# A change to a kernel

A Trainium2 kernel in raw Bass. Each change is traced through the code before it is run; then its result is given, and at the end why.

## The inputs

From the reference program:

~~~python
D_MODEL = 1024
BATCH = 1
SEQ = 512
DEPTH = 2
HEAD_DIM = 64
N_HEADS = 16
DIL_WINDOWS = (128, 512, 2048)
DIL_RATES = (1, 4, 16)
N_DIL = 3
N_KV_HEADS = 2
CMP_STRIDE = 16
CMP_LEN = 32
CMP_HIDDEN = 128
SEL_BLOCK = 64
N_SELECT = 16
SLIDE_WINDOW = 512
D_FF = 2816
Q_BLOCK = 128
ROPE_THETA = 10000.0
EPS = 1e-6
DEPTH_2 = 1
D_MIX = D_MODEL
D_LRU = D_MIX // 2
D_CONV = D_MIX - D_LRU
LRU_HEADS = 8
LRU_HEAD_DIM = D_LRU // LRU_HEADS
LRU_CONV_WIDTH = 4
LRU_C = 8.0
LRU_A_MIN = 0.9
LRU_A_MAX = 0.999
CONV_GROUPS = 8
CONV_GROUP_DIM = D_CONV // CONV_GROUPS
CONF_KERNEL = 31
PEER_HEADS = 8
PEER_N_KEYS = 128
PEER_N_EXPERTS = PEER_N_KEYS ** 2
PEER_D_QUERY = 256
PEER_HALF = PEER_D_QUERY // 2
PEER_TOPK = 16
PEER_BLOCK = 128
_drawn_inputs = setup_inputs
def setup_inputs(seed=0):
    out = dict(first_inputs(seed))
    for name, value in second_inputs(seed + 1).items():
        if name != "x":
            out[name + "_2"] = value
    return out
def setup_inputs(seed=0):
    import zlib
    import numpy as np
    out = dict(_drawn_inputs(seed))
    spreads = {}
    factors = {'a_q_gain': 6.881,
     'a_k_gain': 7.149,
     'kv_norm_g': 4.644,
     'kv_k_gain': 8.0,
     'b_q_gain': 8.0,
     'lru_b_rg_2': 36.591,
     'lru_b_ig_2': 7.661,
     'conf_norm_g_2': 13.964,
     'conf_norm_b_2': 15.289,
     'beta_lru_2': 17.473,
     'beta_conv_2': 18.682,
     'ffn_norm_g_2': 15.642,
     'final_norm_g_2': 8.694,
     'mix_norm_g_2': 2.744}
    for name, (base, spread) in spreads.items():
        noise = np.random.default_rng([zlib.crc32(name.encode()), seed]).standard_normal(out[name].shape)
        drawn = base * np.exp(spread * noise) if base else spread * noise
        out[name] = __import__('jax').numpy.asarray(drawn.astype(out[name].dtype))
    for name, factor in factors.items():
        out[name] = (out[name] * factor).astype(out[name].dtype)
    return out
~~~

## The kernel

This version passes the check below. Parts that the changes do not touch are left out, as marked.

~~~python
import concourse.bass as bass
import numpy as np
from concourse import mybir
from contextlib import ExitStack
F32 = mybir.dt.float32
F32R = mybir.dt.float32r
BF16 = mybir.dt.bfloat16
U32 = mybir.dt.uint32
ALU = mybir.AluOpType
ACT = mybir.ActivationFunctionType
AX = mybir.AxisListType
P = 128
T = 512
D = 1024
KT = D // P
DFF = 2816
FT = DFF // P
HD = 64
NH = 16
NEG = -1.0e30
EPS = 1e-6
SLAB = 2048
NB = T // P
# ... lines 24 to 39 left out
def scratch(k, ctx, name, shape, dt=F32):
    k.made += 1
    return ctx.enter_context(k.nc.sbuf_tensor(f"{name}_{k.made}", shape, dt))
def signals(k, ctx, prefix, names):
    made = {n: ctx.enter_context(k.nc.semaphore(prefix + n)) for n in names}
    ctx.callback(lambda: [k.nc.gpsimd.sem_clear(sem) for sem in made.values()])
    return made
def two_step(eng, count, body, start=0):
# ... lines 48 to 57 left out
def load_slab(k, sp, i, c):
    if isinstance(i, int) and i * 2 + c >= N_SLABS:
        return
    sp.wait_ge(k.raw_free, 2 * i + c + 1)
    sp.dma_start(k.raw[:, c % 2, :], k.w_dram[bass.ds(2 * i + c, 1), :, :].rearrange("a p n -> (a p) n"),
                 ).then_inc(k.raw_in[c % 2], 16)
# ... lines 64 to 94 left out
    def __init__(self, k, ctx, base, ring=ADA_RING):
# ... lines 96 to 116 left out
        k, ve = self.k, self.k.nc.vector
# ... lines 118 to 122 left out
        k, ve = self.k, self.k.nc.vector
        ve.wait_ge(self.s["used"], 16 * i + 8 * half + 8 + self.ring)
        at = bass.ds(16 * i + 8 * (half + self.base), KT)
# ... lines 126 to 129 left out
        k, ve = self.k, self.k.nc.vector
# ... lines 131 to 148 left out
        par_in, const, ones = signals(k, ctx, "init_", ("par_in", "const", "ones")).values()
# ... lines 150 to 208 left out
        last = k.nc.tensor.matmul(bank(k, SUM_BANK, 1, b), ring[:, n % 2, b * P:(b + 1) * P], k.ones[:, 0:1],
                                  start=n == 0 and b == 0, stop=n == KT - 1 and b == NB - 1)
# ... lines 211 to 217 left out
    V = k.nc.vector
# ... lines 219 to 225 left out
        last = k.nc.tensor.matmul(bank(k, rb, P, b * P), k.r4[:, 1, b:b + 1].to_broadcast([P, P]), k.ident[:],
                                  start=True, stop=True)
# ... lines 228 to 235 left out
def norm_low(k, ve, stage, gain, shift, rb, permuted=False, between=None):
    V = k.nc.vector
    ve.wait_ge(k.n["r"], k.heads + 1)
    def scaled(t):
        if t > 1:
            ve.wait_ge(k.n["lo"], KT * k.heads + t - 1)
        src, r, dst = k.h[:, t, :], bank(k, rb), stage[:, t % 2, :]
        if permuted:
            src = src.rearrange("p (m r) -> p r m", r=4)
            r = r.rearrange("p (m r) -> p r m", r=4)
            dst = dst.rearrange("p (r m) -> p r m", r=4)
        V.scalar_tensor_tensor(dst, src, gain[:, t:t + 1], r, ALU.mult, ALU.mult).then_inc(k.n["scaled"], 1)
# ... lines 248 to 258 left out
def stage_ffn(k, name, norm, gate, d=None, ada_base=None):
# ... lines 260 to 394 left out
def bank(k, b, n=T, at=0):
    return k.ps[:, b * T + at:b * T + at + n]
def heads(ap, n=8):
    return ap.rearrange("p (h d) -> p h d", h=n)
def over_heads(ap, n=8):
    return ap.unsqueeze(1).to_broadcast([P, n, ap.shape[1]])
def rope_mul(V, t, a, b, cos, sin):
    V.tensor_tensor(a, t, over_heads(cos), ALU.mult)
    V.tensor_tensor(b[:, :, 0:32], t[:, :, 32:64], over_heads(sin[:, 0:32]), ALU.mult)
    return V.tensor_tensor(b[:, :, 32:64], t[:, :, 0:32], over_heads(sin[:, 32:64]), ALU.mult)
# ... lines 405 to 408 left out
        def sb(name, shape, dt=F32):
            return scratch(k, ctx, name, shape, dt)
        sq, t, a, b = (sb("dp_" + n, [P, T]) for n in ("sq", "t", "a", "b"))
        rot = sb("dp_rot", [P, NB, T])
        ss = sb("dp_ss", [P, 8])
        rinv = sb("dp_rinv", [P, 8])
        rope, gains = sb("dp_rope", [P, NB, 2, HD]), sb("dp_gains", [P, 6, HD])
        tab = sb("dp_tab", [P, NB, 2, HD])
        s = signals(k, ctx, "dp_", ("const", "proj", "sq", "var", "std", "chain", "freed", "rot", "tr", "trc", "tab", "kept"))
        blk = ctx.enter_context(nc.Block(no_gpsimd_drain=True))
        def wait_proj(eng, g, c, r):
            if r < NB - 1:
                eng.wait_ge(s["proj"], 9 * g + 3 * c + r + 1)
            else:
                eng.wait_ge(k.slab_used, 6 * g + f + 2 * c + 1 + 3)
# ... lines 424 to 435 left out
            pe.sem_inc(s["tr"], 4)
# ... lines 437 to 472 left out
            act.sem_inc(s["trc"], 4)
# ... lines 474 to 493 left out
            ve.sem_inc(s["freed"], 4)
# ... lines 495 to 519 left out
                        V.tensor_scalar(ss[:], ss[:], 1.0 / HD, EPS, ALU.mult, ALU.add).then_inc(s["var"], 1)
# ... lines 521 to 533 left out
def stage_attend_dilated(k, d, hf, qkT, vt, mask):
    nc = k.nc
    with ExitStack() as ctx:
        def sb(name, shape, dt=F32):
            return scratch(k, ctx, name, shape, dt)
        W = 6 * P
        qs = sb("da_q", [P, 2, 3, T])
        sm = sb("da_sm", [P, 2, W])
# ... lines 542 to 548 left out
        def queries(h2, hp):
            rows = slice(HD * h2, HD * h2 + HD)
            return rows, qkT[rows, 0, :, bass.ds(hp, 1), :].rearrange("p g a t -> p g (a t)")
        @blk.gpsimd
        def _(gp):
            nc.gpsimd.memset(qs[HD:P, 0], 0.0).then_inc(s["zero"], 1)
            nc.gpsimd.memset(qs[0:HD, 1], 0.0).then_inc(s["zero"], 1)
            gp.sem_inc(s["staged"], 2)
            with gp.Fori(1, 4) as hp:
                for h2 in range(2):
                    gp.wait_ge(s["scores"], 8 * hp + 4 * (h2 + 1))
                    rows, src = queries(h2, hp)
                    nc.gpsimd.tensor_copy(qs[rows, h2, :, :], src).then_inc(s["staged"], 1)
        @blk.tensor
        def _(pe):
            pe.sem_inc(s["scores"], 8)
            pe.sem_inc(s["tr"], 4)
# ... lines 566 to 569 left out
            with pe.Fori(0, 4) as hp:
                def scores(v):
                    h2, rq = divmod(v, NB)
                    pe.wait_ge(s["staged"], 2 * hp + h2 + 1)
                    pe.wait_ge(s["masked"], 8 * hp + v + 1)
                    for g in range(3):
                        kT = qkT[:, 1, g, bass.ds(hp, 1), :].rearrange("p a t -> p (a t)")
                        if g > 0:
                            kT = qkT[:, 1, g, bass.ds(hp, 1), rq * P:(rq + 1) * P].rearrange("p a t -> p (a t)")
                        at, n = (0, T) if g == 0 else (T + (g - 1) * P, P)
                        last = nc.tensor.matmul(k.ps[:, sp0(v) + at:sp0(v) + at + n], qs[:, h2, g, rq * P:(rq + 1) * P],
                                                kT, start=True, stop=True)
                    last.then_inc(s["scores"], 1)
# ... lines 583 to 590 left out
                def values(v):
                    h2, rq = divmod(v, NB)
                    pe.wait_ge(s["ptc"], 16 * hp + 2 * v + 4)
                    pe.wait_ge(s["o"], 8 * hp + v + 3)
                    for j in range(6):
                        g, r = (0, j) if j < 4 else (j - 3, rq)
                        last = nc.tensor.matmul(bank(k, 6 + v % 2, HD), pt[:, v % 2, j * P:(j + 1) * P],
                                                vt[:, g, r, bass.ds(hp * P + h2 * HD, HD)], start=j == 0, stop=j == 5)
                    last.then_inc(s["pv"], 1)
# ... lines 600 to 608 left out
        def _(act):
            act.sem_inc(s["ptc"], 2)
            rows, src = queries(1, 0)
            nc.scalar.activation(qs[rows, 1, :, :], src, ACT.Copy).then_inc(s["first1"], 1)
            with act.Fori(0, 4) as hp:
                def exps(v):
                    act.wait_ge(s["masked"], 8 * hp + v + 3)
                    act.wait_ge(s["o"], 8 * hp + v + 1)
                    nc.scalar.activation(sm[:, v % 2, :], sm[:, v % 2, :], ACT.Exp, scale=HD ** -0.5,
                                         bias=st[:, v % 4, 2:3], accum_out=st[:, v % 4, 3:4]).then_inc(s["exp"], 1)
# ... lines 619 to 630 left out
        def _(ve):
# ... lines 632 to 634 left out
            rows, src = queries(0, 0)
# ... lines 636 to 641 left out
                    ve.sem_inc(s["turn"], 1)
# ... lines 643 to 748 left out
def stage_shared_kv(k, d, mod):
    nc = k.nc
    f = FIRST["wkv"]
    NC = 31
    with ExitStack() as ctx:
        def sb(name, shape, dt=F32):
            return scratch(k, ctx, name, shape, dt)
# ... lines 756 to 760 left out
        rope, gains = sb("kv_rope", [P, NB, 2, HD]), sb("kv_gains", [P, 3, HD])
        sq, t, a, b, rot = (sb("kv_" + n, [P, NB, 2, HD]) for n in ("sq", "t", "a", "b", "rot"))
        st = sb("kv_st", [P, 2, 8])
        kT, vn = sb("nsa_kT", [HD, 2, 2, T]), sb("nsa_v", [P, 2, NB, P])
# ... lines 765 to 867 left out
        def _(ve):
# ... lines 869 to 873 left out
            for i in range(2):
                for part in range(2):
                    for odd in range(2):
                        for h in range(2):
                            src = slice(HD * h, HD * h + HD)
# ... lines 879 to 884 left out
            def norm(c, rows, squares, source, dest, stat, gain):
                ve.wait_ge(s["sq"], c)
                V.tensor_reduce(stat[0], squares, AX.X, ALU.add).then_inc(s["red"], 1)
                ve.wait_ge(s["red"], c)
                V.tensor_scalar(stat[0], stat[0], 1.0 / HD, EPS, ALU.mult, ALU.add).then_inc(s["var"], 1)
# ... lines 890 to 900 left out
            for c in (1, 2):
# ... lines 902 to 904 left out
                V.tensor_copy(vn[:, c - 1, :, :], tok(P, P)).then_inc(s["freed"], 1)
                ve.wait_ge(s["gn"], c)
                both = lambda ap: ap.unsqueeze(2).to_broadcast([P, NB, 2, ap.shape[2]])
                V.tensor_tensor(a[:], t[:], both(rope[:, :, 0, :]), ALU.mult)
                V.tensor_tensor(b[:, :, :, 0:32], t[:, :, :, 32:64], both(rope[:, :, 1, 0:32]), ALU.mult)
                V.tensor_tensor(b[:, :, :, 32:64], t[:, :, :, 0:32], both(rope[:, :, 1, 32:64]), ALU.mult)\
                    .then_inc(s["mul"], 1)
                ve.wait_ge(s["mul"], c)
                if c == 2:
                    ve.wait_ge(s["tr"], 1)
                V.tensor_tensor(rot[:], a[:], b[:], ALU.add).then_inc(s["rot"], 1)
                if c == 1:
                    split_lo(k, 0, f + 3)
            norm(3, NC, sq[0:NC, 0], k2, t[0:NC, 0], (st[0:NC, 0, 0:2], st[0:NC, 1, 0:2]),
# ... lines 919 to 925 stand in the diff
        def sb(name, shape, dt=F32):
# ... lines 927 to 943 stand in the diff
            blocks = vz[:, HD:HD + 16 * P].rearrange("p (n a d) -> p n a d", a=2, d=HD)
# ... lines 945 to 954 stand in the diff
            nc.gpsimd.memset(vcb[:], 0.0).then_inc(s["zero"], 1)
            nc.gpsimd.memset(vz[:, 0:16 * P].rearrange("p (n a d) -> p n a d", a=2, d=HD)[:, :, 0, :], 0.0).then_inc(s["zero"], 1)
            nc.gpsimd.memset(vz[:, 16 * P:16 * P + HD], 0.0).then_inc(s["zero"], 1)
        @blk.tensor
        def _(pe):
            def transposes(c):
                for r in range(NB):
                    pe.wait_ge(s["q"], 4 * c + r + 1)
                    for i in range(2):
                        n = 8 * c + 2 * r + i
                        if n >= 4:
                            pe.wait_ge(s["trc"], n - 3)
# ... lines 967 to 971 left out
            for c in range(2):
                for part in range(2):
                    slab_ready(k, 0, f + 2 * c + part)
                    for r in range(NB):
                        if part == 0 and c == 1:
                            pe.wait_ge(s["freed"], r + 1)
                        for j in range(4):
                            kt = 4 * part + j
                            if c == 0 and r == 0:
                                norm_tile(k, pe, kt)
                            last = mm3_moving(k, bank(k, r), k.xh[:, kt, r * P:(r + 1) * P],
                                              k.xl[:, kt, r * P:(r + 1) * P], (f + 2 * c + part) % 2, j * T, T,
                                              kt == 0, kt == KT - 1)
# ... lines 985 to 1002 stand in the diff
                for n in range(8 * c, 8 * c + 8):
                    r, i = divmod(n - 8 * c, 2)
                    act.wait_ge(s["tr"], n + 1)
                    nc.scalar.activation(qT[:, i, 4 * c:4 * c + 4, r * P:(r + 1) * P], heads(bank(k, 4 + n % 4), 4),
                                         ACT.Copy).then_inc(s["trc"], 1)
            norm_high(k, act, q[:, 0], norm[1], lambda: split_hi(k, 0, f + 1))
            act.wait_ge(s["const"], 48)
# ... lines 1010 to 1090 stand in the diff
        def head(g):
            return g // 2, g % 2
        def span(b):
            return b * (b + 1) // 2 * P, (b + 1) * P
# ... lines 1095 to 1098 left out
        def chunk(g, c):
            return 13 * (g // 4) + 3 * (g % 4) + c + (g % 4 > 2)
# ... lines 1101 to 1107 left out
        def queries(h):
            own, other = slice(HD * (h % 2), HD * (h % 2) + HD), slice(HD - HD * (h % 2), P - HD * (h % 2))
            return own, other, qT[own, :, h // 2, :]
        @blk.sync
        def _(sp):
            sp.dma_start(causal[:], d["mask_causal"]).then_inc(s["const"], 16)
            sp.dma_start(mcmp[:], d["mask_cmp"]).then_inc(s["const"], 16)
# ... lines 1115 to 1135 stand in the diff
                for part in range(2):
                    last = nc.tensor.matmul(bank(k, u % 2, n), qs[:, h % 4, 1, b * P:(b + 1) * P], kk[:, part, at:at + n],
                                            start=part == 0, stop=part == 1)
# ... lines 1139 to 1145 stand in the diff
                    for h2 in range(2):
                        for part in range(2):
                            last = nc.tensor.matmul(bank(k, u % 2, NC, (2 * b + h2) * NC),
                                                    qs[:, (2 * p + h2) % 4, 0, b * P:(b + 1) * P], kc[:, part, at:at + NC],
                                                    start=part == 0, stop=part == 1)
                last.then_inc(s["s"], 1)
            def room(n):
                if n > 3:
                    pe.wait_ge(s["copied"], n - 3)
                return 2 + n % 4
# ... lines 1156 to 1166 stand in the diff
                to = room(chunk_c(p))
                for b in range(NB):
                    last = nc.tensor.transpose(k.ps[0:2 * NC, to * T + b * P:to * T + (b + 1) * P],
                                               smc[:, p % 2, b, :, :].rearrange("p h n -> p (h n)"), k.ident[:])
                last.then_inc(s["tr"], 1)
            def values(g, c):
                h, i = head(g)
                p = h // 2
                if g % 4 == 0 and c == 0 and p > 1:
                    pe.wait_ge(s["o"], p - 1)
                pe.wait_ge(s["copied"], chunk(g, c) + 1)
                for kb, at in CHUNKS[c]:
                    v = (64 if h % 2 == 0 else 0) + P * (8 * i + 2 * kb + h // 8)
                    n = (NB - kb) * P
                    last = nc.tensor.matmul(bank(k, 6 + p % 2, n, kb * P), vz[:, v:v + P], pt_at(g, c, at, n),
                                            start=g % 4 == 0 and c == 0, stop=g % 4 == 3 and c == 2)
                if c == 2:
                    last.then_inc(s["pv"], 1)
            def values_c(p):
# ... lines 1186 to 1223 stand in the diff
            own, _, src = queries(0)
            A(qs[own, 0, :, :], src, ACT.Copy).then_inc(s["qhi0"], 1)
            def exps(g, b):
# ... lines 1227 to 1238 stand in the diff
                if c == 0 and g > 2:
                    act.wait_ge(s["pv"], g - 2)
                A(pt_at(g, c, 0, WIDTH[c]), bank(k, 2 + n % 4, WIDTH[c]), ACT.Copy).then_inc(s["copied"], 1)
            def copy_c(p):
                n = chunk_c(p)
                act.wait_ge(s["tr"], n + 1)
                if p > 1:
                    act.wait_ge(s["pvc"], p - 1)
                A(ptc[:, p % 2, :], k.ps[0:2 * NC, (2 + n % 4) * T:(3 + n % 4) * T], ACT.Copy).then_inc(s["copied"], 1)
# ... lines 1248 to 1277 stand in the diff
            V = nc.vector
            def maximum(g, b):
# ... lines 1280 to 1304 stand in the diff
                groups = c.rearrange("p b h n -> p (b h) n")
                ve.wait_ge(s["s"], u + 1)
                if p > 1:
                    ve.wait_ge(s["tr"], chunk_c(p - 2) + 1)
                V.tensor_tensor(c, bank(k, u % 2, 2 * NB * NC).rearrange("p (b h n) -> p b h n", b=NB, h=2),
                                mcmp[:].unsqueeze(2).to_broadcast([P, NB, 2, NC]), ALU.add).then_inc(s["maxed"], 1)
                ve.wait_ge(s["maxed"], u + 1)
                flat = mc[:].rearrange("p b h -> p (b h)")
                V.tensor_reduce(flat, groups, AX.X, ALU.max).then_inc(s["cmax"], 1)
                ve.wait_ge(s["cmax"], p + 1)
# ... lines 1315 to 1320 stand in the diff
                ve.wait_ge(s["cexp"], p + 1)
                if p:
                    ve.wait_ge(s["cscaled"], p)
                flat = dc[:].rearrange("p b h -> p (b h)")
                V.tensor_reduce(flat, groups, AX.X, ALU.add).then_inc(s["csum"], 1)
                ve.wait_ge(s["csum"], p + 1)
                V.tensor_scalar(flat, flat, 1e-30, None, ALU.max).then_inc(s["cden"], 1)
                ve.wait_ge(s["cden"], p + 1)
                V.reciprocal(rc[:].rearrange("p b h -> p (b h)"), flat).then_inc(s["crd"], 1)
                ve.wait_ge(s["crd"], p + 1)
                V.tensor_tensor(wc[:], rc[:], gates[:, :, 2 * p:2 * p + 2], ALU.mult).then_inc(s["cw"], 1)
                ve.wait_ge(s["cw"], p + 1)
                V.tensor_tensor(groups, groups, wc[:].rearrange("p b h -> p (b h)").unsqueeze(2)
                                .to_broadcast([P, 2 * NB, NC]), ALU.mult).then_inc(s["cscaled"], 1)
# ... lines 1335 to 1365 stand in the diff
    with ExitStack() as ctx:
        qT = scratch(k, ctx, "nsa_qT", [P, 2, 8, T])
        kk = scratch(k, ctx, "nsa_k", [P, 2, 2 * 2 * T], F32R)
        kc = scratch(k, ctx, "nsa_kc", [P, 2, 2 * 32], F32R)
# ... lines 1370 to 1377 stand in the diff
EARLY = (8, 20, 32, 44)
def conv_tap(k, glu, acc, n):
    V = k.nc.vector
# ... lines 1381 to 1385 left out
def stage_mixer_in(k, d, norm, z, glu, acc):
# ... lines 1387 to 1464 left out
def stage_conv_branch(k, d, glu, acc, y):
    nc = k.nc
    with ExitStack() as ctx:
        diag = scratch(k, ctx, "cv_diag", [P, 4, P])
        sq = scratch(k, ctx, "cv_sq", [P, 4, T])
# ... lines 1470 to 1476 left out
        def _(act):
# ... lines 1478 to 1490 left out
            for t in range(4):
                act.wait_ge(s["n"], t + 1)
                nc.scalar.activation(y[:, 4 + t, :], acc[:, t, :], ACT.Silu, scale=col(k, "cn_g", t),
                                     bias=col(k, "cn_b", t)).then_inc(s["y"], 1)
# ... lines 1495 to 1509 left out
                nc.tensor.matmul(bank(k, 4 + t), gones[:], sq[:, t, :], start=True, stop=True).then_inc(s["var"], 1)
# ... lines 1511 to 1530 left out
def stage_lru_branch(k, d, z, y):
    nc = k.nc
    with ExitStack() as ctx:
# ... lines 1534 to 1559 left out
        def _(act):
# ... lines 1561 to 1563 left out
            for dr in range(2):
                if dr == 1:
                    act.wait_ge(s["h"], 1)
                for j in range(2):
                    for t in range(4):
                        act.wait_ge(s["mm"], 8 * dr + 4 * j + t + 1)
                        nc.scalar.activation((r if j == 0 else i_)[:, t, :], bank(k, 4 * j + t), ACT.Sigmoid,
                                             bias=col(k, "b_rg" if j == 0 else "b_ig", 4 * dr + t)).then_inc(s["gate"], 1)
# ... lines 1572 to 1647 left out
        sq = scratch(k, ctx, "tn_sq", [P, 8, T])
# ... lines 1649 to 1718 left out
ROWS = 4
# ... lines 1720 to 1731 left out
def stage_peer(k, d, norm, out):
# ... lines 1733 to 1735 left out
    with ExitStack() as ctx:
        def into(stack):
            return lambda name, shape, dt=F32: scratch(k, stack, name, shape, dt)
        sb = into(ctx)
# ... lines 1740 to 1743 left out
        rows, x_tok = sb("ph_rows", [P, ROWS, D]), sb("ph_x", [P, D])
# ... lines 1745 to 1788 left out
        def value_steps(eng, body, between=None):
# ... lines 1790 to 1890 left out
        def scores(pe, i, c):
            pe.wait_ge(s["qc"], 2 * i + c + 1)
            if not (isinstance(i, int) and 2 * i + c < 1):
                pe.wait_ge(s["sc"], 2 * i + c)
            for half in range(2):
                for r in range(NB):
                    last = nc.tensor.matmul(bank(k, 4 + half, P, r * P), qt[:, c % 2, half, r * P:(r + 1) * P],
                                            keys[:, bass.ds(4 * i + 2 * c + half, 1), :].rearrange("p a n -> p (a n)"),
                                            start=True, stop=True)
            last.then_inc(s["smm"], 1)
# ... lines 1901 to 1918 left out
        def values(pe, h, j, first=False, final=False):
# ... lines 1920 to 1998 left out
            def exps(i, c):
                act.wait_ge(s["sub"], 2 * i + c + 1)
                A(ex[:], diff[:], ACT.Exp).then_inc(s["ex"], 1)
# ... lines 2002 to 2331 left out
    rope = np.stack([np.concatenate([c, c], 1), np.concatenate([-s, s], 1)], 1)
# ... lines 2333 to 2351 left out
        src = np.asarray(a[name], np.float32)[0].reshape(2, 4, 2, HD, HD)
# ... lines 2353 to 2357 left out
    gains = np.concatenate([a["a_q_gain"][0], a["a_k_gain"][0], a["b_q_gain"], a["kv_k_gain"]], 0).astype(f)
    out = constants(np)
    out.update(
        gains=np.broadcast_to(gains[None], (P, 10, HD)),
        keys=np.asarray(a["peer_sub_keys_2"], f).reshape(16, P, P).transpose(2, 0, 1),
# ... lines 2363 to 2373 left out
def build(nc, d, out):
# ... lines 2375 to 2377 left out
    with ExitStack() as ctx:
        def sb(name, shape, dt=F32):
            return ctx.enter_context(nc.sbuf_tensor(name, shape, dt))
# ... lines 2381 to 2384 left out
        k.ident = sb("ident", [P, P])
# ... lines 2386 to 2389 left out
        k.xh = sb("x_hi", [P, KT, T], F32R)
        k.xl = sb("x_lo", [P, KT, T], F32R)
        k.raw = sb("raw", [P, 2, SLAB])
        k.whi = sb("w_hi", [P, 2, SLAB], F32R)
        k.wlo = sb("w_lo", [P, 2, SLAB], F32R)
        k.ps = ctx.enter_context(nc.psum_tensor("ps", [P, 8 * T], F32))
# ... lines 2396 to 2401 left out
        k.slab_used = ctx.enter_context(nc.semaphore("slab_used"))
# ... lines 2403 to 2444 left out
    def put(name, a, at=0):
# ... lines 2446 to 2476 left out
        ident=np.eye(P, dtype=f), c_rows=np.broadcast_to(np.asarray(c, f), (P, D)), w_ada=np.concatenate(ada, 0), slabs=slabs,
# ... lines 2478 to 2491 left out
~~~

## The check

Each version is built for the chip and then run in the instruction-level simulator with its race detector on. The run must end, and the outputs must be finite and agree with the reference within bounds. A version can fail by a data race, a semaphore race, a deadlock, NaN or inf, wrong values, a read of memory that it has not written, or a refusal by the build. The simulator fills memory that was never written with NaN and refuses most reads of bytes that still belong to an earlier tile.

## Change 1, to the kernel above

~~~diff
--- before.py
+++ after.py
@@ -919,7 +919,7 @@
                  gains[0:NC, 0, :].unsqueeze(1).to_broadcast([NC, 2, HD]))
             V.tensor_copy(vc[:].rearrange("p h d -> p (h d)"), k.ps[0:NC, 7 * T + P:7 * T + 2 * P]).then_inc(s["vc"], 1)
     k.heads += 1
-def stage_project_nsa(k, d, norm, qT, gates, kk, kc, vz, vcb):
+def stage_project_nsa(k, d, norm, qT, gates, rs, kk, kc, vz, vcb):
     nc = k.nc
     f = FIRST["wq"]
     with ExitStack() as ctx:
@@ -927,17 +927,22 @@
             return scratch(k, ctx, name, shape, dt)
         sq, a, b = (sb("nq_" + n, [P, T]) for n in ("sq", "a", "b"))
         q = sb("nq_q", [P, NB, 2, T])
-        ss, rinv = sb("nq_ss", [P, 8]), sb("nq_rinv", [P, 8])
-        rope, gains = sb("nq_rope", [P, NB, 2, HD]), sb("nq_gains", [P, 1, HD])
+        gT = sb("nq_gT", [48, T])
+        rope, tab = sb("nq_rope", [P, NB, 2, HD]), sb("nq_tab", [P, NB, 2, HD])
         wg, wgh, wgl = sb("nq_wg", [P, KT, 48]), sb("nq_wgh", [P, KT, 48], F32R), sb("nq_wgl", [P, KT, 48], F32R)
+        gains = sb("nq_gains", [P, 1, HD])
+        ss = sb("nq_ss", [P, NB, NH])
         kT, kcp = sb("nq_kT", [HD, 2, 2, T]), sb("nq_kcp", [HD, 2, 32])
-        s = signals(k, ctx, "nq_", ("zero", "keys", "keys_hi", "keys_lo", "const", "proj", "sq", "red", "var", "std", "rinv", "freed", "gn", "mul", "q", "tr", "trc", "wgh",
-              "wgl", "gates", "kept"))
+        s = signals(k, ctx, "nq_", ("zero", "keys", "keys_hi", "keys_lo", "const", "proj", "sq", "red", "var", "std", "freed", "mul",
+              "q", "tr", "trc", "tab", "wgh", "wgl", "gates", "gT", "gtr", "gcopy", "kept"))
         blk = ctx.enter_context(nc.Block(no_gpsimd_drain=True))
+        def wait_proj(eng, c, r):
+            eng.wait_ge(*((s["proj"], 3 * c + r + 1) if r < 3 else (k.slab_used, f + 2 * c + 4)))
         @blk.sync
         def _(sp):
             for dst, src in ((rope[:], d["rope_nat"]), (gains[:], d["gains"][:, 6:7, :]), (wg[:], d["w_gate"])):
                 sp.dma_start(dst, src).then_inc(s["const"], 16)
+            load_slab(k, sp, 0, f + 2)
             sp.dma_start(kT[:], k.kv_dram["kT"]).then_inc(s["keys"], 16)
             sp.wait_ge(s["zero"], 4)
             sp.dma_start(kcp[:, :, 0:31], k.kv_dram["kcT"]).then_inc(s["keys"], 16)
@@ -945,10 +950,13 @@
             sp.dma_start(blocks[:, :, 0, :], k.kv_dram["vn"].rearrange("p i b (v d) -> p (i b v) d", d=HD)).then_inc(s["kept"], 16)
             for h in range(2):
                 sp.dma_start(vcb[32 * h:32 * h + 31, :, HD * h:HD * h + HD], k.kv_dram["vc"]).then_inc(s["kept"], 16)
-            for c in range(4):
+            for c in range(1, 4):
                 load_slab(k, sp, 0, f + 2 + c)
             sp.dma_start(k.h_dram, k.h[:].rearrange("p k t -> p (k t)")).then_inc(s["kept"], 16)
-            sp.wait_ge(s["kept"], 64)
+            sp.wait_ge(s["keys_lo"], 1)
+            sp.dma_start(kk[HD:P].bitcast(F32), kk[0:HD].bitcast(F32)).then_inc(s["kept"], 16)
+            sp.dma_start(kc[HD:P].bitcast(F32), kc[0:HD].bitcast(F32)).then_inc(s["kept"], 16)
+            sp.wait_ge(s["kept"], 96)
         @blk.gpsimd
         def _(gp):
             nc.gpsimd.memset(kcp[:], 0.0).then_inc(s["zero"], 1)
@@ -985,18 +993,22 @@
                         if part == 1 and r < NB - 1:
                             last.then_inc(s["proj"], 1)
                     last.then_inc(k.slab_used, 1)
+                    if part == 1 and c == 0:
+                        pe.wait_ge(s["wgl"], 1)
+                        out = k.ps[0:48, 4 * T:5 * T]
+                        for kt in range(KT):
+                            nc.tensor.matmul(out, wgh[:, kt, :], k.xh[:, kt, :], start=kt == 0, stop=False)
+                            nc.tensor.matmul(out, wgh[:, kt, :], k.xl[:, kt, :], start=False, stop=False)
+                            last = nc.tensor.matmul(out, wgl[:, kt, :], k.xh[:, kt, :], start=False, stop=kt == KT - 1)
+                        last.then_inc(s["gates"], 1)
                     if part == 0 and c == 1:
+                        pe.wait_ge(s["gT"], 1)
+                        for r in range(NB):
+                            last = nc.tensor.transpose(bank(k, 5, 48, 64 * r), gT[:, r * P:(r + 1) * P], k.ident[0:48, 0:48])
+                        last.then_inc(s["gtr"], 1)
+                        pe.wait_ge(s["gcopy"], 1)
                         transposes(0)
             transposes(1)
-            pe.wait_ge(s["wgl"], 1)
-            pe.wait_ge(s["freed"], 8)
-            for r in range(NB):
-                for kt in range(KT):
-                    out, xh, xl = bank(k, 0, 48, 64 * r), k.xh[:, kt, r * P:(r + 1) * P], k.xl[:, kt, r * P:(r + 1) * P]
-                    nc.tensor.matmul(out, xh, wgh[:, kt, :], start=kt == 0, stop=False)
-                    nc.tensor.matmul(out, xh, wgl[:, kt, :], start=False, stop=False)
-                    last = nc.tensor.matmul(out, xl, wgh[:, kt, :], start=False, stop=kt == KT - 1)
-            last.then_inc(s["gates"], 1)
         @blk.scalar
         def _(act):
             def copies(c):
@@ -1010,81 +1022,85 @@
             nc.scalar.activation(wgh[:], wg[:], ACT.Copy).then_inc(s["wgh"], 1)
             for c in range(2):
                 if c == 1:
+                    act.wait_ge(s["gates"], 1)
+                    nc.scalar.activation(gT[:], k.ps[0:48, 4 * T:5 * T], ACT.Sigmoid).then_inc(s["gT"], 1)
                     split_hi(k, 0, f + 2 * c + 1)
+                    act.wait_ge(s["gtr"], 1)
+                    nc.scalar.activation(gates[:, :, 0:48], bank(k, 5, 4 * 64).rearrange("p (r n) -> p r n", r=NB)[:, :, 0:48],
+                                         ACT.Copy).then_inc(s["gcopy"], 1)
                     copies(0)
                 split_hi(k, 0, f + 2 * c + 2)
                 if c == 0:
                     act.wait_ge(s["keys"], 32)
-                    for half in range(2):
-                        rows = slice(HD * half, HD * half + HD)
-                        nc.scalar.activation(kc[rows, 0, :], kcp[:].rearrange("p v n -> p (v n)"), ACT.Copy)
-                        last = nc.scalar.activation(kk[rows, 0, :], kT[:].rearrange("p b v t -> p (b v t)"), ACT.Copy)
-                    last.then_inc(s["keys_hi"], 1)
+                    nc.scalar.activation(kc[0:HD, 0, :], kcp[:].rearrange("p v n -> p (v n)"), ACT.Copy)
+                    nc.scalar.activation(kk[0:HD, 0, :], kT[:].rearrange("p b v t -> p (b v t)"), ACT.Copy).then_inc(s["keys_hi"], 1)
                 for r in range(NB):
                     n = 4 * c + r
-                    act.wait_ge(*((s["proj"], 3 * c + r + 1) if r < 3 else (k.slab_used, f + 2 * c + 4)))
+                    wait_proj(act, c, r)
+                    if n:
+                        act.wait_ge(s["red"], n)
                     nc.scalar.activation(sq[:], bank(k, r), ACT.Square).then_inc(s["sq"], 1)
-                    act.wait_ge(s["var"], n + 1)
-                    nc.scalar.activation(ss[:], ss[:], ACT.Sqrt).then_inc(s["std"], 1)
+            act.wait_ge(s["var"], 1)
+            nc.scalar.activation(rs[:], ss[:], ACT.Sqrt).then_inc(s["std"], 1)
             copies(1)
-            act.wait_ge(s["gates"], 1)
-            nc.scalar.activation(gates[:, :, 0:48], bank(k, 0, 4 * 64).rearrange("p (r n) -> p r n", r=NB)[:, :, 0:48], ACT.Sigmoid)
         @blk.vector
         def _(ve):
             V = nc.vector
             norm_low(k, ve, q[:, 0], norm[0], norm[1], SUM_BANK, between=lambda: split_lo(k, 0, f + 1))
             ve.wait_ge(s["wgh"], 1)
             V.tensor_tensor(wgl[:], wg[:], wgh[:].bitcast(F32), ALU.subtract).then_inc(s["wgl"], 1)
+            V.tensor_tensor(tab[:, :, 0, :], rope[:, :, 0, :], gains[:].to_broadcast([P, NB, HD]), ALU.mult)
+            V.tensor_tensor(tab[:, :, 1, 0:32], rope[:, :, 1, 0:32], gains[:, :, 32:64].to_broadcast([P, NB, 32]), ALU.mult)
+            V.tensor_tensor(tab[:, :, 1, 32:64], rope[:, :, 1, 32:64], gains[:, :, 0:32].to_broadcast([P, NB, 32]), ALU.mult)\
+                .then_inc(s["tab"], 1)
             for c in range(2):
                 if c == 1:
                     split_lo(k, 0, f + 2 * c + 1)
                 split_lo(k, 0, f + 2 * c + 2)
                 if c == 0:
                     ve.wait_ge(s["keys_hi"], 1)
-                    for half in range(2):
-                        rows = slice(HD * half, HD * half + HD)
-                        for dst, src in ((kc, kcp[:].rearrange("p v n -> p (v n)")), (kk, kT[:].rearrange("p b v t -> p (b v t)"))):
-                            last = V.tensor_tensor(dst[rows, 1, :], src, dst[0:HD, 0, :].bitcast(F32), ALU.subtract)
-                    last.then_inc(s["keys_lo"], 1)
+                    V.tensor_tensor(kc[0:HD, 1, :], kcp[:].rearrange("p v n -> p (v n)"), kc[0:HD, 0, :].bitcast(F32), ALU.subtract)
+                    V.tensor_tensor(kk[0:HD, 1, :], kT[:].rearrange("p b v t -> p (b v t)"), kk[0:HD, 0, :].bitcast(F32),
+                                    ALU.subtract).then_inc(s["keys_lo"], 1)
+                    ve.wait_ge(s["tab"], 1)
                 for r in range(NB):
                     n = 4 * c + r
-                    ve.wait_ge(s["sq"], n + 1)
-                    V.tensor_reduce(ss[:], heads(sq[:]), AX.X, ALU.add).then_inc(s["red"], 1)
-                    ve.wait_ge(s["red"], n + 1)
-                    V.tensor_scalar(ss[:], ss[:], 1.0 / HD, EPS, ALU.mult, ALU.add).then_inc(s["var"], 1)
-                    ve.wait_ge(s["std"], n + 1)
-                    V.reciprocal(rinv[:], ss[:]).then_inc(s["rinv"], 1)
-                    ve.wait_ge(s["rinv"], n + 1)
+                    raw = heads(bank(k, r))
+                    wait_proj(ve, c, r)
+                    if n:
+                        ve.wait_ge(s["q"], n)
                     if c == 1:
                         ve.wait_ge(s["tr"], 2 * r + 2)
-                    V.tensor_tensor(heads(q[:, r, 0, :]), heads(bank(k, r)), rinv[:].unsqueeze(2)
-                                    .to_broadcast([P, 8, HD]), ALU.mult).then_inc(s["freed"], 1)
-                    ve.wait_ge(s["freed"], n + 1)
-                    V.tensor_tensor(heads(q[:, r, 0, :]), heads(q[:, r, 0, :]), over_heads(gains[:, 0, :]), ALU.mult)\
-                        .then_inc(s["gn"], 1)
-                    ve.wait_ge(s["gn"], n + 1)
-                    rope_mul(V, heads(q[:, r, 0, :]), heads(a[:]), heads(b[:]), rope[:, r, 0, :], rope[:, r, 1, :])\
-                        .then_inc(s["mul"], 1)
+                    V.tensor_tensor(heads(q[:, r, 0, :]), raw, over_heads(gains[:, 0, :]), ALU.mult)
+                    rope_mul(V, raw, heads(a[:]), heads(b[:]), tab[:, r, 0, :], tab[:, r, 1, :]).then_inc(s["mul"], 1)
+                    ve.wait_ge(s["sq"], n + 1)
+                    V.tensor_reduce(ss[:, r, 8 * c:8 * c + 8], heads(sq[:]), AX.X, ALU.add).then_inc(s["red"], 1)
                     ve.wait_ge(s["mul"], n + 1)
+                    ve.sem_inc(s["freed"], 1)
                     V.tensor_tensor(q[:, r, 1, :], a[:], b[:], ALU.add).then_inc(s["q"], 1)
-                    ve.wait_ge(s["q"], n + 1)
+            ve.wait_ge(s["red"], 8)
+            V.tensor_scalar(ss[:], ss[:], 1.0 / HD, EPS, ALU.mult, ALU.add).then_inc(s["var"], 1)
+            ve.wait_ge(s["std"], 1)
+            V.reciprocal(ss[:], rs[:]).then_inc(s["var"], 1)
+            ve.wait_ge(s["var"], 2)
+            V.tensor_scalar(rs[:], ss[:], HD ** -0.5, None, ALU.mult)
     k.heads += 1
-def stage_attend_nsa(k, d, qT, gates, kk, kc, vz, vcb):
+def stage_attend_nsa(k, d, qT, gates, rs, kk, kc, vz, vcb):
     nc = k.nc
     NC, G, PAIRS = 32, 2 * NH, NH // 2
     with ExitStack() as ctx:
         def sb(name, shape, dt=F32):
             return scratch(k, ctx, name, shape, dt)
         qs = sb("na_q", [P, 4, 2, T], F32R)
-        sm = sb("na_sm", [P, 3, 10 * P])
+        sm = sb("na_sm", [P, 4, 10 * P])
         smc = sb("na_smc", [P, 2, NB, 2, NC])
         ptc = sb("na_ptc", [2 * NC, 2, T])
         causal, mcmp = sb("na_causal", [P, T]), sb("na_cmp", [P, NB, NC])
-        mx, ng, den = sb("na_mx", [P, 3, NB]), sb("na_ng", [P, 3, NB]), sb("na_den", [P, 3, NB])
+        mx, ng, den = sb("na_mx", [P, 4, NB]), sb("na_ng", [P, 4, NB]), sb("na_den", [P, 4, NB])
         rd, w = sb("na_rd", [P, 2, NB]), sb("na_w", [P, 2, NB])
         mc, dc, rc, wc = (sb("na_" + n, [P, NB, 2]) for n in ("mc", "dc", "rc", "wc"))
         pt = k.h[:].rearrange("p k t -> p (k t)")
-        s = signals(k, ctx, "na_", ("const", "qhi0", "first", "qhi", "staged", "s", "maxed", "neg", "exp", "rden", "w", "scaled",
+        s = signals(k, ctx, "na_", ("const", "qhi0", "qhi", "staged", "s", "maxed", "neg", "exp", "rden", "w", "scaled", "scaled3", "cshift",
                                     "tr", "copied", "pv", "pvc", "cmax", "cclamp", "cneg", "cexp", "csum", "cden", "crd", "cw",
                                     "cscaled", "xh", "o"))
         blk = ctx.enter_context(nc.Block(no_gpsimd_drain=True))
@@ -1115,21 +1131,18 @@
         @blk.gpsimd
         def _(gp):
             for h in range(1, NH):
-                own, other, src = queries(h)
+                own, _, src = queries(h)
                 if h >= 4:
                     gp.wait_ge(s["s"], item(2 * (h - 4) + 1, 3) + 1)
                     gp.wait_ge(s["s"], item_c((h - 4) // 2) + 1)
                 nc.gpsimd.tensor_copy(qs[own, h % 4, :, :], src).then_inc(s["qhi"], 1)
-                gp.wait_ge(s["qhi"], h)
-                nc.gpsimd.tensor_tensor(qs[other, h % 4, :, :], src, qs[own, h % 4, :, :].bitcast(F32),
-                                        ALU.subtract).then_inc(s["staged"], 1)
         @blk.tensor
         def _(pe):
             def scores(g, b):
                 h, i = head(g)
                 u = item(g, b)
                 if b == 0 and i == 0:
-                    pe.wait_ge(*((s["staged"], h) if h else (s["first"], 1)))
+                    pe.wait_ge(s["staged"], h + 1)
                 if u > 1:
                     pe.wait_ge(s["maxed"], u - 1)
                 n, at = (b + 1) * P, (2 * i + h // 8) * T
@@ -1139,7 +1152,7 @@
                 last.then_inc(s["s"], 1)
             def scores_c(p):
                 u = item_c(p)
-                pe.wait_ge(s["staged"], 2 * p + 1)
+                pe.wait_ge(s["staged"], 2 * p + 2)
                 pe.wait_ge(s["maxed"], u - 1)
                 at = p // 4 * NC
                 for b in range(NB):
@@ -1156,11 +1169,12 @@
             def turn(g, c):
                 if c == 0:
                     pe.wait_ge(s["scaled"], g + 1)
+                    pe.wait_ge(s["scaled3"], g + 1)
                 to = room(chunk(g, c))
                 for kb, at in CHUNKS[c]:
                     for b in range(kb, NB):
                         src = span(b)[0] + kb * P
-                        last = nc.tensor.transpose(bank(k, to, P, at + (b - kb) * P), sm[:, g % 3, src:src + P], k.ident[:])
+                        last = nc.tensor.transpose(bank(k, to, P, at + (b - kb) * P), sm[:, g % 4, src:src + P], k.ident[:])
                 last.then_inc(s["tr"], 1)
             def turn_c(p):
                 pe.wait_ge(s["cscaled"], p + 1)
@@ -1186,38 +1200,34 @@
                 pe.wait_ge(s["copied"], chunk_c(p) + 1)
                 nc.tensor.matmul(bank(k, 6 + p % 2), vcb[:, p // 4, :], ptc[:, p % 2, :], start=False, stop=False)\
                     .then_inc(s["pvc"], 1)
-            for g in range(3):
-                for b in range(NB):
-                    scores(g, b)
-                if g == 1:
-                    scores_c(0)
-            for c in range(3):
-                turn(0, c)
-            for g in range(G):
-                ahead = g + 3
-                if ahead < G:
-                    scores(ahead, 0)
-                values(g, 0)
-                if ahead < G:
-                    scores(ahead, 1)
-                if g + 1 < G:
+            for g in range(-4, G):
+                ahead, now, turned = g + 4 < G, g >= 0, 0 <= g + 1 < G
+                if ahead:
+                    scores(g + 4, 0)
+                if now:
+                    values(g, 0)
+                if ahead:
+                    scores(g + 4, 1)
+                if turned:
                     turn(g + 1, 0)
-                if ahead < G:
-                    scores(ahead, 2)
-                values(g, 1)
-                if g + 1 < G:
+                if ahead:
+                    scores(g + 4, 2)
+                if now:
+                    values(g, 1)
+                if turned:
                     turn(g + 1, 1)
-                if ahead < G:
-                    scores(ahead, 3)
-                values(g, 2)
-                if g + 1 < G:
+                if ahead:
+                    scores(g + 4, 3)
+                if now:
+                    values(g, 2)
+                if turned:
                     turn(g + 1, 2)
-                if g % 4 == 1:
+                if g % 4 == 1 and now:
                     turn_c(g // 4)
-                if g % 4 == 2:
+                if g % 4 == 2 and now:
                     values_c(g // 4)
-                    if ahead < G:
-                        scores_c(ahead // 4)
+                if g % 4 == 1 and ahead:
+                    scores_c((g + 4) // 4)
         @blk.scalar
         def _(act):
             A = nc.scalar.activation
@@ -1227,12 +1237,16 @@
                 at, n = span(b)
                 if b == 0:
                     act.wait_ge(s["neg"], g + 1)
-                A(sm[:, g % 3, at:at + n], sm[:, g % 3, at:at + n], ACT.Exp, scale=HD ** -0.5, bias=ng[:, g % 3, b:b + 1],
-                  accum_out=den[:, g % 3, b:b + 1]).then_inc(s["exp"], 1)
+                A(sm[:, g % 4, at:at + n], sm[:, g % 4, at:at + n], ACT.Exp, scale=rs[:, b, g // 2:g // 2 + 1], bias=ng[:, g % 4, b:b + 1],
+                  accum_out=den[:, g % 4, b:b + 1]).then_inc(s["exp"], 1)
             def exps_c(p):
                 act.wait_ge(s["cneg"], p + 1)
                 flat = smc[:, p % 2].rearrange("p b h n -> p (b h n)")
-                A(flat, flat, ACT.Exp, scale=HD ** -0.5).then_inc(s["cexp"], 1)
+                A(flat, flat, ACT.Exp).then_inc(s["cexp"], 1)
+            def scale_last(g):
+                at, n = span(3)
+                act.wait_ge(s["w"], g + 1)
+                A(sm[:, g % 4, at:at + n], sm[:, g % 4, at:at + n], ACT.Copy, scale=w[:, g % 2, 3:4]).then_inc(s["scaled3"], 1)
             def copy(g, c):
                 n = chunk(g, c)
                 act.wait_ge(s["tr"], n + 1)
@@ -1248,30 +1262,23 @@
             def out_high(p):
                 act.wait_ge(s["pv"], 4 * p + 4)
                 A(k.xh[:, p, :], bank(k, 6 + p % 2), ACT.Copy).then_inc(s["xh"], 1)
-            for g in range(2):
+            for g in range(-4, G):
+                if g % 4 == 0 and g > 0:
+                    out_high(g // 4 - 1)
                 for b in range(NB):
-                    exps(g, b)
-            exps_c(0)
-            for c in range(3):
-                copy(0, c)
-            for g in range(G):
-                for b in range(2):
-                    if g + 2 < G:
-                        exps(g + 2, b)
-                if g % 4 == 0 and g:
-                    out_high(g // 4 - 1)
-                if g + 1 < G:
-                    copy(g + 1, 0)
-                for b in range(2, NB):
-                    if g + 2 < G:
-                        exps(g + 2, b)
+                    if 0 <= g + 3 < G:
+                        exps(g + 3, b)
+                    if b == 1 and 0 <= g + 1 < G:
+                        copy(g + 1, 0)
+                if 0 <= g + 2 < G:
+                    scale_last(g + 2)
                 for c in range(1, 3):
-                    if g + 1 < G:
+                    if 0 <= g + 1 < G:
                         copy(g + 1, c)
-                if g % 4 == 1:
+                if g % 4 == 1 and g > 0:
                     copy_c(g // 4)
-                if g % 4 == 3 and g + 1 < G:
-                    exps_c(g // 4 + 1)
+                if g % 4 == 2 and g + 4 < G:
+                    exps_c((g + 4) // 4)
             out_high(PAIRS - 1)
         @blk.vector
         def _(ve):
@@ -1280,25 +1287,35 @@
                 u = item(g, b)
                 at, n = span(b)
                 ve.wait_ge(s["s"], u + 1)
-                if b == 0 and g > 2:
-                    ve.wait_ge(s["tr"], chunk(g - 3, 2) + 1)
-                V.tensor_tensor_reduce(out=sm[:, g % 3, at:at + n], in0=bank(k, u % 2, n), in1=causal[:, T - n:T], scale=1.0,
-                                       scalar=-3e38, op0=ALU.add, op1=ALU.max, accum_out=mx[:, g % 3, b:b + 1])\
+                if b == 0 and g > 3:
+                    ve.wait_ge(s["tr"], chunk(g - 4, 2) + 1)
+                V.tensor_tensor_reduce(out=sm[:, g % 4, at:at + n], in0=bank(k, u % 2, n), in1=causal[:, T - n:T], scale=1.0,
+                                       scalar=-3e38, op0=ALU.add, op1=ALU.max, accum_out=mx[:, g % 4, b:b + 1])\
                     .then_inc(s["maxed"], 1)
             def negative(g):
                 ve.wait_ge(s["maxed"], item(g, 3) + 1)
-                V.tensor_scalar(ng[:, g % 3, :], mx[:, g % 3, :], -1e29, -HD ** -0.5, ALU.max, ALU.mult).then_inc(s["neg"], 1)
-            def scaled(g):
+                V.scalar_tensor_tensor(ng[:, g % 4, :], mx[:, g % 4, :], -1.0, rs[:, :, g // 2], ALU.mult, ALU.mult)\
+                    .then_inc(s["neg"], 1)
+            def weights(g):
                 h, i = head(g)
                 ve.wait_ge(s["exp"], 4 * g + 4)
-                V.reciprocal(rd[:, g % 2, :], den[:, g % 3, :]).then_inc(s["rden"], 1)
+                if g > 1:
+                    ve.wait_ge(s["scaled3"], g - 1)
+                V.reciprocal(rd[:, g % 2, :], den[:, g % 4, :]).then_inc(s["rden"], 1)
                 ve.wait_ge(s["rden"], g + 1)
                 V.tensor_tensor(w[:, g % 2, :], rd[:, g % 2, :], gates[:, :, NH * (1 + i) + h], ALU.mult).then_inc(s["w"], 1)
-                ve.wait_ge(s["w"], g + 1)
-                for b in range(NB):
-                    at, n = span(b)
-                    last = V.tensor_scalar(sm[:, g % 3, at:at + n], sm[:, g % 3, at:at + n], w[:, g % 2, b:b + 1], None, ALU.mult)
-                last.then_inc(s["scaled"], 1)
+            def scale(g, b):
+                at, n = span(b)
+                if b == 0:
+                    ve.wait_ge(s["w"], g + 1)
+                last = V.tensor_scalar(sm[:, g % 4, at:at + n], sm[:, g % 4, at:at + n], w[:, g % 2, b:b + 1], None, ALU.mult)
+                if b == 2:
+                    last.then_inc(s["scaled"], 1)
+            def staged(h):
+                own, other, src = queries(h)
+                ve.wait_ge(*((s["qhi"], h) if h else (s["qhi0"], 1)))
+                V.tensor_tensor(qs[other, h % 4, :, :], src, qs[own, h % 4, :, :].bitcast(F32), ALU.subtract)\
+                    .then_inc(s["staged"], 1)
             def shifted_c(p):
                 u = item_c(p)
                 c = smc[:, p % 2]
@@ -1315,6 +1332,9 @@
                 V.tensor_scalar(flat, flat, -1e29, None, ALU.max).then_inc(s["cclamp"], 1)
                 ve.wait_ge(s["cclamp"], p + 1)
                 V.tensor_tensor(groups, groups, flat.unsqueeze(2).to_broadcast([P, 2 * NB, NC]), ALU.subtract)\
+                    .then_inc(s["cshift"], 1)
+                ve.wait_ge(s["cshift"], p + 1)
+                V.tensor_tensor(c, c, rs[:, :, 2 * p:2 * p + 2].unsqueeze(3).to_broadcast([P, NB, 2, NC]), ALU.mult)\
                     .then_inc(s["cneg"], 1)
             def scaled_c(p):
                 groups = smc[:, p % 2].rearrange("p b h n -> p (b h) n")
@@ -1335,31 +1355,33 @@
             def out_low(p):
                 ve.wait_ge(s["xh"], p + 1)
                 V.tensor_tensor(k.xl[:, p, :], bank(k, 6 + p % 2), k.xh[:, p, :].bitcast(F32), ALU.subtract).then_inc(s["o"], 1)
-            ve.wait_ge(s["qhi0"], 1)
-            own, other, src = queries(0)
-            V.tensor_tensor(qs[other, 0, :, :], src, qs[own, 0, :, :].bitcast(F32), ALU.subtract).then_inc(s["first"], 1)
+            staged(0)
             ve.wait_ge(s["const"], 32)
-            for g in range(3):
-                for b in range(NB):
-                    maximum(g, b)
-                negative(g)
-                if g == 1:
-                    shifted_c(0)
-            scaled(0)
-            scaled(1)
-            for g in range(G):
-                if g + 3 < G:
-                    for b in range(NB):
-                        maximum(g + 3, b)
-                    negative(g + 3)
-                if g % 4 == 0:
-                    scaled_c(g // 4)
-                if g + 2 < G:
-                    scaled(g + 2)
-                if g % 4 == 0 and g:
+            for g in range(-4, G):
+                scaling, ahead = 0 <= g + 2 < G, g + 4 < G
+                if scaling:
+                    weights(g + 2)
+                if ahead:
+                    maximum(g + 4, 0)
+                    maximum(g + 4, 1)
+                if scaling:
+                    scale(g + 2, 0)
+                    scale(g + 2, 1)
+                if ahead:
+                    maximum(g + 4, 2)
+                if scaling:
+                    scale(g + 2, 2)
+                if ahead:
+                    maximum(g + 4, 3)
+                    negative(g + 4)
+                if g % 2 == 0 and g // 2 + 3 < NH:
+                    staged(g // 2 + 3)
+                if g % 4 == 3 and g + 1 < G:
+                    scaled_c((g + 1) // 4)
+                if g % 4 == 0 and g > 0:
                     out_low(g // 4 - 1)
-                if g % 4 == 2 and g + 3 < G:
-                    shifted_c((g + 3) // 4)
+                if g % 4 == 1 and ahead:
+                    shifted_c((g + 4) // 4)
             out_low(PAIRS - 1)
 def stage_nsa(k, d, norm, gate):
     nc = k.nc
@@ -1370,8 +1392,9 @@
         vz = scratch(k, ctx, "nsa_v", [P, 17 * P])
         vcb = scratch(k, ctx, "nsa_vc", [64, 2, P])
         gates = scratch(k, ctx, "nsa_gates", [P, NB, 64])
-        stage_project_nsa(k, d, norm, qT, gates, kk, kc, vz, vcb)
-        stage_attend_nsa(k, d, qT, gates, kk, kc, vz, vcb)
+        rs = scratch(k, ctx, "nsa_rs", [P, NB, NH])
+        stage_project_nsa(k, d, norm, qT, gates, rs, kk, kc, vz, vcb)
+        stage_attend_nsa(k, d, qT, gates, rs, kk, kc, vz, vcb)
     stage_out_projection(k, "bwo", gate, attention=False, saved=True)
 TAPS, MARGIN = 31, 15
 BY_VE = 3
~~~

### Trace

1. Hunks in order.
 - `stage_project_nsa` gains `rs`; it adds `gT`, `tab`, `ss [P,NB,NH]` and semaphores `tab/gT/gtr/gcopy`, dropping `rinv/gn`.
 - Sync: `load_slab(f+2)` moves up; two SBUF copies fill `kk[HD:P]` and `kc[HD:P]`; `kept` goes to 96.
 - PE: gate matmuls move into bank 4 transposed, then four transposes go into bank 5.
 - ACT: sigmoid into `gT`, copy to `gates`, one Sqrt at the end.
 - VE: RoPE on raw projections with `tab`; statistics are finished last into `rs`.
 - `stage_attend_nsa`: `sm/mx/ng/den` go from 3 to 4 slots; `first` goes, `scaled3/cshift` come; the low halves of `qs` move from GpSimd to VE; ACT scales block 3; all engine loops run `range(-4, G)`.
 - `stage_nsa` allocates `rs`.

2. Sync. The old `kept` total was 64: one `vn`, two `vcb`, one `h_dram`. Two more DMAs make 96, the new wait. The copies wait `keys_lo >= 1`, incremented by the `kk` subtract, with the `kc` subtract ahead of it on the FIFO VE queue; VE itself waited `keys_hi`. Source and destination are bitcast to F32 alike, so no cast is asked of a HWDGE queue (the Trainium skill's DMA page reserves casts to GpSimd). Whether the builder objects to F32R matmul operands filled through an F32 view is not shown; the bytes were already rounded.

3. Sync blocking. `load_slab(f+2)` keeps its own `raw_free` wait and stays first among the slab loads. The `keys_lo` wait sits after load f+5, which needs slab f+3 split in VE's c=1; `keys_lo` comes in c=0. No cycle.

4. Gates. PE waits `wgl >= 1`, which VE sets after `norm_low`. Output `k.ps[0:48, 4*T:5*T]` is 512 fp32, one bank, one start and one stop. ACT waits `gates`, writes `gT`; PE waits `gT`, transposes [48,128] blocks to bank 5 at columns 0, 64, 128, 192. `gcopy` is waited before `transposes(0)` reuses banks 4 to 7. ACT reaches `gates` after its c=0 squares, which need VE `red`, which needs nothing later from PE. ACT's `split_hi(f+3)` between needs slab f+1 used, incremented before the gate matmuls. Closed.

5. Does raw RoPE equal the old result? `tab[...,1,0:32]` is sin[0:32] times gain[32:64], and `rope_mul` pairs it with t[32:64]; the other half matches. The missing factor 1/rms is per head and row, and appears in `rs` as `HD**-0.5`/rms. `ss[:, r, 8*c:8*c+8]` puts head 8c+j at its own index, the same order as `qT[:, i, 4*c:4*c+4]`.

6. Reuse of `a`, `b`, `q`, `sq`, banks. At n=0 VE waits `wait_proj`; q's norm staging was consumed before PE could project. At n=1 it waits `q >= 1` before rewriting `a`, `b`. At n=4, `tr >= 2` covers `q[:,0]`; at n=7, `tr >= 8`. ACT waits `red >= n` before rewriting `sq`. `ve.sem_inc(s["freed"],1)` follows waits on both `sq n+1` and `mul n+1`, so both readers of bank r are finished before PE overwrites it.

7. Can VE and ACT read bank r together? Yes: both start from `wait_proj`, VE with `raw`, ACT with Square. The Trainium skill's PSUM page counts reads against reads as a bank collision on silicon. Formerly VE's read came after `sq`. Both are reads of identical stable bytes, so no ordinary write race exists. The printed dilated stage also has a `wait_proj(eng, ...)` shared by engines, but its callers are left out. Whether the detector reports read-read overlap is not settled by the print; it stays the open risk.

8. Tail of projection: `red 8`, `var 1`, Sqrt into `rs`, `std 1`, reciprocal, `var 2`, scale into `rs`. Each read-after-write has its wait; block end hands over `rs`.

9. Attend item order. PE emits scores(g+4,0..3), then `scores_c((g+4)//4)` at g%4==1: c(0) after g'=1, c(1) after g'=5, as before. VE emits `maximum(g+4,*)` then `shifted_c` at the same residue, so `s` and `maxed` counts agree. Chunk order keeps `turn_c` after turn of 4p+2, as before.

10. First trips. VE: `staged(0)`; g=-4: maxima of 0, `negative(0)`, `staged(1)`. PE g=-3: `scores_c(0)` needs `staged >= 2`, met. ACT g=-3: `exps(0)`. VE g=-2: `weights(0)`, scales 0..2; ACT g=-2: `scale_last(0)`, then `exps_c(0)`, whose `cneg` came from VE g=-3. VE g=-1: `scaled_c(0)`. PE g=-1: `turn(0)`, both `scaled` and `scaled3` at 1.

11. Middle, g=8. VE `weights(10)` needs exps(10) from ACT g=7 and `scaled3 >= 9` from ACT g=6. `maximum(12,0)` needs turn(8,2), PE g=7. PE `turn(9,*)` needs scales from VE and ACT g=7. ACT `out_high(1)` needs `pv 8`, PE g=7, which needs nothing from ACT g=8. Values of p=2 need `o >= 1`, VE g=4. The waits point backwards.

12. Last trips: `exps_c(7)` at g=26, `scaled_c(7)` at 27, `staged(15)` at 24, `turn(31)` at 30, `values(31)` at 31, `out_high(7)` after. Counts complete.

13. Hazards on four slots. `sm[g%4]` is rewritten after `tr` of chunk(g-4,2), whose PE turn waited both scale semaphores. `ng` and `den` follow the same chain. `w[g%2]` is protected by `scaled3 >= g-1` from ACT and by VE's own wait `rden >= g+1`. In `shifted_c` the in-place multiply waits `cshift`.

14. `staged(h)`: GpSimd writes the high half after head h-4's scores, VE waits `qhi >= h`; both VE inputs start on `own`, one quadrant. For h=4, VE is at g=2 and the needed item(1,3) is long issued. No stall.

15. Exponentials: `scale=rs`, `bias=-mx*rs` equals the old expression; each causal row has its diagonal, so the removed clamp is not needed. Compressed rows keep the clamp, then multiply by positive `rs`; masked entries still underflow to 0.

16. Space grows about 5.5 KiB in attend; the globals are partly left out, so no total forms.

17. Forecast: a pass. The riskiest new access is the shared bank-r read; reuse is closed by `ve.sem_inc(s["freed"], 1)` behind `sq` and `mul`, while a report of read-read conflict or a refusal over F32R copies or space remains possible.

Verdict before the run: it passes the check (chance of passing: 77 in 100).

### Result

The version failed with a data race.

~~~text
PsumBankConflict: PSUM bank conflict (core 0): DVE READ(ps) and the earlier Activation READ(ps) both use PSUM bank 0, partitions 0-31, and nothing orders them: the earlier instruction is Activation instruction #743 and engine DVE is only synchronized with Activation instructions through #742.
Prior Instruction I-11970 : ACT Activation wait:S[nq_proj]>=1 out=[dt.float32@nq_sq_72_set:[[512, 128], [1, 512]]] in=[dt.float32@ps_set:[[4096, 128], [1, 512]], 0, 1, 0] func=ActivationFunctionType.Square  update:S[nq_sq]++1
Current Instruction I-12083 : DVE TensorTensor wait:S[nq_proj]>=1 out=[dt.float32@nq_q_75_set:[[4096, 128], [1, 512]]] in=[dt.float32@ps_set:[[4096, 128], [1, 512]], dt.float32@nq_gains_82_set:[[64, 128], [0, 8], [1, 64]]] op=AluOpType.mult 
~~~

## Trying a fix

Step 7 found this. Activation #743 is the Square, the DVE instruction is the first product on `raw`; both wait only `nq_proj` >= 1 and read bank 0. VE's `sq` wait, placed after `rope_mul`, must precede that product, ordering all three reads in every round.

~~~diff
--- before.py
+++ after.py
@@ -1072,7 +1072,7 @@
                     if c == 1:
                         ve.wait_ge(s["tr"], 2 * r + 2)
+                    ve.wait_ge(s["sq"], n + 1)
                     V.tensor_tensor(heads(q[:, r, 0, :]), raw, over_heads(gains[:, 0, :]), ALU.mult)
                     rope_mul(V, raw, heads(a[:]), heads(b[:]), tab[:, r, 0, :], tab[:, r, 1, :]).then_inc(s["mul"], 1)
-                    ve.wait_ge(s["sq"], n + 1)
                     V.tensor_reduce(ss[:, r, 8 * c:8 * c + 8], heads(sq[:]), AX.X, ALU.add).then_inc(s["red"], 1)
                     ve.wait_ge(s["mul"], n + 1)
~~~

With the moved wait, each VE read of bank r follows ACT's Square. Square n needs only the projection and `red` up to n, both from earlier work, so no cycle appears. Counts and space stay unchanged, and `freed` still follows both readers. A second fault in the gate path or the four-slot attention could have been hidden, but their printed waits agree, so a pass is likely. Chance of passing: 84 in 100.

The patched version passed the check.

The run confirms that moving the `sq` wait ends the conflict and that the check finds no second fault behind it; the patched version was not run on a chip. It cures the fault and gives up VE's products overlapping the Square. Making ACT wait for `mul` at `n + 1` before the Square, with VE's `sq` wait left where change 1 put it, would also order the pair; both together would deadlock. "all three reads": VE reads `raw` four times. "needs only": c=1 Squares also queue behind `gates`, `gtr` and `tr` waits.

## Why change 1 failed

The deciding rule comes from the Trainium skill's PSUM page, and the check enforces it: two different engines on one bank and 32-partition quadrant must be ordered, reads against reads included. Before the change VE's read stood behind `sq`, `var` and `std`.

A chip would be harmed too if the reads overlap, and a shared release makes that likely (not run). That page measured ScalarE-read with VectorE-read raising the error on 20 of 20 executes, with colliding readers mostly getting wrong data.

The trace in hindsight. Step 7 found the exact pair and then let it go. It named the page's rule, set it aside as "on silicon", and argued "Both are reads of identical stable bytes, so no ordinary write race exists". That assumes a conflict needs a write, which the rule it had just cited denies. The dilated stage's `wait_proj(eng, ...)` could not excuse the pair, since its callers are not printed.

Step 7 itself noted that the old VE read came after `sq`; the moved read had lost that ordering, and the patched version restores it. Step 6 holds, but it orders PE's overwrite behind both readers, not the readers against each other.

Step 17 then ranked an unordered pair as a residual risk. Step 16's growth is slightly high: 5120 + 48 + 256 = 5424 bytes, about 5.3 KiB. Step 1's "all engine loops" is too wide: GpSimd keeps `for h in range(1, NH):`, and only the PE, ACT and VE loops become `range(-4, G)`.

To carry over. When a change moves one engine's PSUM read ahead of a wait on another engine's read of the same bank, check that some wait still orders the two. Two engines' reads of one bank and quadrant already break the rule when both only wait for the producer's semaphore and nothing orders one after the other.
